# A change to a kernel

A Trainium2 kernel in raw Bass. Each change is traced through the code before it is run; then its result is given, and at the end why.

## The inputs

From the reference program:

~~~python
D_MODEL = 1024
BATCH = 1
SEQ = 256
DEPTH = 2
GRID_W = 64
CTX_LEN = 256
N_DIFF_HEADS = 6
DIFF_HEAD_DIM = 64
DIFF_V_DIM = 2 * DIFF_HEAD_DIM
N_FOURIER_GROUPS = 4
FOURIER_GROUP_DIM = 64
ATTN_QK_W = N_DIFF_HEADS * 2 * DIFF_HEAD_DIM
ATTN_V_W = N_DIFF_HEADS * DIFF_V_DIM
FOURIER_W = N_FOURIER_GROUPS * FOURIER_GROUP_DIM
EVEN_IN_W = 2 * ATTN_QK_W + ATTN_V_W + FOURIER_W
EVEN_MIX_W = ATTN_V_W + FOURIER_W
CONV_K = 3
N_EXPERTS = 16
EC_CAPACITY_FACTOR = 2
D_EXPERT = 1024
ROPE_BASE = 10000.0
Q_BLOCK = 128
EPS = 1e-6
N_EVEN = (DEPTH + 1) // 2
N_ODD = DEPTH // 2
DEPTH_2 = 1
N_MEM = 256
MIX_WIDTH = D_MODEL
M_HEADS = 4
M_WIDTH = MIX_WIDTH // 2
M_DV = M_WIDTH // M_HEADS
M_DK = M_DV // 2
CONV_K_2 = 4
CHUNK = 64
F_BIAS_LO = 3.0
F_BIAS_HI = 6.0
A_HEADS = 4
A_DV = 128
A_WIDTH = A_HEADS * A_DV
Q_LORA = 256
KV_LORA = 128
NOPE_DIM = 128
ROPE_DIM = 64
A_QK = NOPE_DIM + ROPE_DIM
ROPE_THETA = 10000.0
IN_COLS = sum(IN_SPLITS)
X_HEADS = 4
X_HD = 128
def setup_inputs(seed=0):
    out = dict(first_inputs(seed))
    for name, value in second_inputs(seed + 1).items():
        if name != "x":
            out[name + "_2"] = value
    return out
def setup_inputs(seed=0):
    import zlib
    import numpy as np
    out = dict(_drawn_inputs(seed))
    spreads = {}
    factors = {'norm_mix': 3.496,
     'norm_ffn': 4.217,
     'attn_q_norm': 8.0,
     'attn_k_norm': 8.0,
     'lam_k1': 4.058,
     'lam_q2': 4.459,
     'lam_k2': 6.682,
     'attn_subln': 5.81,
     'norm_mix_g_2': 2.934,
     'conv_b_2': 5.713,
     'b_igate_2': 197.112,
     'm_out_g_2': 29.011,
     'cq_norm_g_2': 7.738,
     'ckv_norm_g_2': 4.293,
     'qk_norm_q_2': 6.693,
     'qk_norm_k_2': 7.789,
     'a_out_g_2': 18.761,
     'norm_x_g_2': 8.0,
     'norm_mem_g_2': 8.0,
     'xq_norm_g_2': 8.0,
     'xk_norm_g_2': 8.0,
     'norm_ffn_g_2': 13.04}
    for name, (base, spread) in spreads.items():
        noise = np.random.default_rng([zlib.crc32(name.encode()), seed]).standard_normal(out[name].shape)
        drawn = base * np.exp(spread * noise) if base else spread * noise
        out[name] = __import__('jax').numpy.asarray(drawn.astype(out[name].dtype))
    for name, factor in factors.items():
        out[name] = (out[name] * factor).astype(out[name].dtype)
    return out
~~~

## The kernel

This version passes the check below. Parts that the changes do not touch are left out, as marked.

~~~python
from contextlib import ExitStack
import numpy as np
import concourse.bass as bass
from concourse import mybir
ALU = mybir.AluOpType
ACT = mybir.ActivationFunctionType
AX = mybir.AxisListType.X
F32 = mybir.dt.float32
F32R = mybir.dt.float32r
I32 = mybir.dt.int32
P = 128
D = 1024
SEQ = 256
TT = SEQ // P
KD = D // P
EPS = 1e-6
NEXP = 16
CAP = 2 * SEQ // NEXP
# ... lines 19 to 22 left out
LAM_INIT = 0.8 - 0.6
PI = float(np.pi)
TABLE = {}
# ... lines 26 to 32 stand in the diff
ROWS = {}
_at = 0
for _name, _n in (("norm_mix", 16), ("norm_ffn", 16), ("norm_mix_g_2", 8), ("norm_x_g_2", 8),
# ... lines 36 to 42 left out
def constant_table():
    t = np.zeros((P, TABLE_COLS), np.float32)
    def put(name, a):
        at, n = TABLE[name]
        t[:, at:at + n] = np.asarray(a, np.float64).reshape(-1, n)
    p = np.arange(P)
    put("ident", np.eye(P))
    put("rank", np.tile(np.arange(1, CAP + 1), (P, 1)))
    tok = p[:, None] + P * np.arange(TT)[None, :]
    inv = (np.float32(10000.0) ** (-np.arange(16, dtype=np.float32) / np.float32(16))).astype(np.float32)
    ar = (tok // 64).astype(np.float32)[..., None] * inv
    ac = (tok % 64).astype(np.float32)[..., None] * inv
    put("cos", np.cos(np.concatenate([ar, ar, ac, ac], -1).astype(np.float64)).reshape(P, 128))
    put("sin", np.sin(np.concatenate([-ar, ar, -ac, ac], -1).astype(np.float64)).reshape(P, 128))
    ang = 2 * np.pi * ((tok[..., None] * np.arange(SEQ)) % SEQ) / SEQ
    put("dft_cos", np.cos(ang).reshape(P, 512) / 128.0)
    put("dft_sin", np.sin(ang).reshape(P, 512) / 128.0)
    same = (p[:, None] // 64) == (p[None, :] // 64)
    ang = 2 * np.pi * ((p[:, None] % 64) * (p[None, :] % 64) % 64) / 64
    put("grp_cos", np.where(same, np.cos(ang), 0.0))
# ... lines 63 to 68 stand in the diff
    pick = np.zeros((P, 4, P))
    for h in range(4):
        pick[h, h] = 1.0
    put("pick", pick.reshape(P, 512))
    pick = np.zeros((P, 4, P))
    for j in range(4):
        pick[32 * j, j] = 1.0
    put("pick_ada", pick.reshape(P, 512))
    return t
class Signal:
    def __init__(self, sem):
        self.sem, self.given, self.taken = sem, 0, {}
    def give(self, ins):
        self.given += 1
        ins.then_inc(self.sem, 1)
        return self.given
    def take(self, eng, n=1):
        self.taken[eng.engine] = self.taken.get(eng.engine, 0) + n
        eng.wait_ge(self.sem, self.taken[eng.engine])
# ... lines 88 to 93 left out
def weight_units(w):
    units = []
    def rows(name, a, first, n):
# ... lines 97 to 104 left out
    def ada(l, ch):
        rows(f"ada{l}.{ch}", w["ada_w"][l][:, ch * D:(ch + 1) * D], 0, 4)
    for ch in (0, 1):
# ... lines 108 to 111 left out
    for ch in range(2, 6):
# ... lines 113 to 117 left out
    for ch in range(6):
# ... lines 119 to 142 left out
def build(nc, w, out):
    ctx = ExitStack()
    with ctx:
        def sb(name, shape, dt=F32):
            return ctx.enter_context(nc.sbuf_tensor(name, shape, dt))
        def sem(name):
            return ctx.enter_context(nc.semaphore(name))
        with nc.sbuf_tensor("ring_split", [P, SLOTS, UNIT], F32R) as ring_split:
            pass
        ring = sb("ring", [P, SLOTS, UNIT])
        table = sb("table", [P, TABLE_COLS])
        x = sb("x", [P, TT, D])
        xn = sb("xn", [P, TT, D])
        hT = sb("hT", [P, KD, SEQ])
        vec = sb("vec", [P, NROWS])
        cond = sb("cond", [P, KD, 32])
        ada_row = sb("ada_row", [P, 6, 256])
# ... lines 160 to 168 stand in the diff
        with nc.sbuf_tensor("scratch_split", [P, 13824], F32R) as scratch_split:
            pass
        scratch = sb("scratch", [P, 13824])
        def carve(base, kb, *shape, parts=P):
            n = int(np.prod(shape))
            at = int(kb * 256)
            v = base[0:parts, at:at + n]
            if len(shape) == 1:
                return v
            names = "abcd"[:len(shape)]
            return v.rearrange(f"p ({' '.join(names)}) -> p {' '.join(names)}",
                               **{c: s for c, s in zip(names, shape)})
        S = scratch[:, :]
        XN = xn[:, :, :].rearrange("p t d -> p (t d)")
        HT = hT[:, :, :].rearrange("p k s -> p (k s)")
        TB = table[:, :]
        GT = gate[:, :]
        def tab(name, *shape):
            at, n = TABLE[name]
            v = table[:, at:at + n]
            if not shape:
                return v
            names = "abcd"[:len(shape)]
            return v.rearrange(f"p ({' '.join(names)}) -> p {' '.join(names)}",
                               **{c: s for c, s in zip(names, shape)})
        ident = tab("ident")
        vec_rows, cond_rows = carve(S, 8, P), carve(S, 9, P, parts=16)
        cos1, sin1 = tab("cos", TT, 64), tab("sin", TT, 64)
        dft_cos, dft_sin = tab("dft_cos", TT, SEQ), tab("dft_sin", TT, SEQ)
        mask_q, mask_k = tab("mask_q", TT, SEQ), tab("mask_k", TT, SEQ)
        zeros = mask_k[:, 0, P:SEQ]
        pick, pick_ada = tab("pick", 4, P), tab("pick_ada", 4, P)
        st_at = [0]
        def stat(n):
# ... lines 203 to 205 left out
            return st[:, a:a + n]
        def vcol(name, k=0, n=1):
            at = ROWS[name][0] + k
            return vec[:, at:at + n]
# ... lines 210 to 215 stand in the diff
        f0 = carve(S, 30, TT, 256)
        k0T, q0T = carve(S, 32, HD, 512), carve(S, 44, HD, SEQ)
        spec, w0T = carve(S, 50, 2, 2, SEQ), carve(S, 6, 2, 4, P)
# ... lines 219 to 222 left out
        take_p, take_w = carve(S, 16, TT, NEXP, CAP), carve(S, 20, TT, NEXP, CAP)
        xs = carve(S, 24, KD, CAP)
        w_rep = carve(S, 25, TT, 4, CAP)
        silu_s, act_s = carve(S, 26, 256), carve(S, 27, 256)
        actT = carve(S, 28, 2, P)
        comb = carve(S, 29, SEQ)
        y_s = carve(S, 30, D)
        aff = carve(S, 35, TT, NEXP)
        affT = carve(S, 36, 2, SEQ, parts=16)
# ... lines 232 to 237 stand in the diff
        vm, og = carve(S, 9, TT, 4, 129), carve(S, 14, TT, 512)
        cq, ckv = carve(S, 18, TT, 256), carve(S, 20, TT, 128)
        kr = carve(S, 21, TT, 64)
        cqT, ckvT = carve(S, 22, 2, SEQ), carve(S, 24, 1, SEQ)
        qa, kv = carve(S, 25, TT, 768), carve(S, 31, TT, 1024)
        qmT, kmT = carve(S, 39, 4, SEQ, parts=64), carve(S, 43, 4, SEQ, parts=64)
        kaT, qaT = carve(S, 47, 4, SEQ), carve(XN, 0, 4, SEQ)
        qrT, krT = carve(GT, 0, 4, SEQ, parts=64), carve(S, 51, SEQ, parts=64)
        hm, oa = carve(S, 0, TT, 512), carve(S, 4, TT, 512)
        g_rows = carve(TB, TABLE["dft_cos"][0] / 256.0, 4, SEQ, parts=4)
        g_rows2 = carve(S, 24, 4, SEQ, parts=4)
        sq_t = carve(S, 20, 2, 512)
        trig = tab("cos", 2, TT, 32)
        trig_t = tab("sin", 2, TT, 32)
# ... lines 252 to 258 left out
        hid_hi, hid_lo = carve(SR, 24, 2, 2, SEQ), carve(SR, 28, 2, 2, SEQ)
        banks = [ctx.enter_context(nc.psum_tensor(f"bank{b}", [P, 512], F32)) for b in range(8)]
        landed = [sem(f"landed{s}") for s in range(SLOTS)]
# ... lines 262 to 268 stand in the diff
        def sig(name):
            if name not in signals:
                signals[name] = Signal(sem(name))
            return signals[name]
        place, turns, nxt, ada_open = {}, [0] * 8, [0], [True]
        def tile(pe, name, bank=None):
            if bank is None:
                if nxt[0] % 8 == 7 and ada_open[0]:
                    nxt[0] += 1
                bank = nxt[0] % 8
                nxt[0] += 1
            if turns[bank]:
                pe.wait_ge(free[bank], turns[bank])
            turns[bank] += 1
            assert name not in place, name
            place[name] = (bank, turns[bank])
            return banks[bank]
        def done(name, ins):
            ins.then_inc(full[place[name][0]], 1)
        def product(eng, name):
            b, n = place[name]
            eng.wait_ge(full[b], n)
            return banks[b]
        def copied(eng, name):
            b, n = place[name]
            eng.wait_ge(free[b], n)
        def empty(eng, name, ins):
            b, n = place[name]
            ins.then_inc(free[b], 1)
            eng.wait_ge(free[b], n)
# ... lines 299 to 349 left out
        MOE_READ = sem("moe_read")
        gathered, xs_scaled = sem("gathered"), sem("xs_scaled")
        xs_ready, rep_ready = sem("xs_ready"), sem("rep_ready")
        rep_turned, comb_ready = sem("rep_turned"), sem("comb_ready")
        silu_ready, act_ready = sem("silu_ready"), sem("act_ready")
        act_turned, actT_ready = sem("act_turned"), sem("actT_ready")
        y_left, y_right, combined = sem("y_left"), sem("y_right"), sem("combined")
# ... lines 357 to 387 left out
        def pe_ada(pe, l, ch, u):
# ... lines 389 to 393 left out
            for a in range(2):
                k = 2 * u + a
                for j in range(4):
                    mm = nc.tensor.matmul(T[32 * j:32 * j + 32, c0:c0 + 256], cond[:, k, :],
                                          W[:, a, j * 256:j * 256 + 256], start=(k == 0), stop=(k == 7))
            if u == 3 and ch % 2:
                done(name, mm)
                unit_done_with((f"ada{l}.{ch}", u), name)
            else:
                unit_done((f"ada{l}.{ch}", u), mm)
        def pe_ada_cols(pe, l, n):
            for c in ((0,), (1, 2))[n]:
                copied(pe, f"ada{l}.{c}")
            T = tile(pe, f"adaT{l}.{n}")
            for i in range(4):
                ch, b = 3 * n + i // 2, i % 2
# ... lines 410 to 418 stand in the diff
                done(f"gate{l}.{ch}.{n}", mm)
        def pe_attend(pe, name, n_it, keys, score, value, lag=1):
            def scores(i):
                T = tile(pe, f"{name}s{i}")
                mm = score(T, i)
                done(f"{name}s{i}", mm)
            def turn(i):
# ... lines 426 to 428 left out
                for b in range(keys(i)):
                    mm = nc.tensor.transpose(T[:, b * P:(b + 1) * P], e[:, b * P:(b + 1) * P], ident)
                done(f"{name}p{i}", mm)
# ... lines 432 to 447 left out
        def pe_split_unit(pe, p, n):
            sig("w_split").take(pe)
            release[seat[SPLIT_ORDER[p][n]]] = (sig("w_split").sem, sig("w_split").taken[pe.engine])
            return [z[n % 2].rearrange("p (k n) -> p k n", k=KD) for z in w_parts[p]]
        def pe_turned_split(pe, p, n, name, h, bank=None):
# ... lines 453 to 461 left out
            done(name, mm)
            b, c = place[name]
            unit_parts_read[p][n] = (full[b], c)
        def pe_natural_split(pe, p, n, name, h):
            hi, lo = pe_split_unit(pe, p, n)
            T = tile(pe, name)
            for t in range(TT):
                for k in range(KD):
                    for i, (ht, wt) in enumerate(((h[0], hi), (h[0], lo), (h[1], hi))):
                        mm = nc.tensor.matmul(T[:, t * 256:t * 256 + 256], ht[:, k, t * P:(t + 1) * P],
                                              wt[:, k, :], start=(k + i == 0), stop=(k == KD - 1 and i == 2))
            done(name, mm)
            b, c = place[name]
# ... lines 475 to 501 stand in the diff
            sig("take_ready").take(pe)
# ... lines 503 to 508 stand in the diff
                for k in range(KD):
                    for t in range(TT):
                        mm = nc.tensor.matmul(banks[2][:, k * CAP:(k + 1) * CAP], xn[:, t, k * P:(k + 1) * P],
                                              take_p[:, t, e, :], start=(t == 0), stop=(t == 1))
                mm.then_inc(gathered, 1)
                pe.wait_ge(xs_ready, e + (e0 + 1))
                for m in range(2):
                    for k in range(KD):
# ... lines 517 to 524 left out
                        if k % 2:
                            mm.then_inc(MOE_READ, 1)
                pe.wait_ge(rep_ready, e + (e0 + 1))
# ... lines 528 to 531 left out
                pe.wait_ge(act_ready, e + (e0 + 1))
                for b in range(2):
                    mm = nc.tensor.transpose(TR[:, b * P:(b + 1) * P], act_s[:, b * P:(b + 1) * P], ident)
                mm.then_inc(act_turned, 1)
                pe.wait_ge(actT_ready, e + (e0 + 1))
# ... lines 537 to 539 left out
                for n in range(2):
                    for b in range(2):
                        for j in range(4):
                            mm = nc.tensor.matmul(
                                Y[n][32 * j:32 * j + 32, :], actT[:, b, 32 * j:32 * j + 32],
                                ring[:, down[j][0], b * D + n * 512:b * D + (n + 1) * 512],
                                start=(b == 0), stop=(b == 1))
# ... lines 547 to 560 stand in the diff
            pe_turn_rows(pe, name, xn if src is None else src)
        @block.tensor
        def _(pe):
            pe.wait_ge(loads["ident"], 16)
            pe.wait_ge(loads["cond"], 32)
            T = tile(pe, "cond")
            done("cond", nc.tensor.transpose(T[:, 0:16], cond_rows[:, :], ident[0:16, 0:16]))
            copied(pe, "cond")
            for ch in (0, 1):
                for u in range(4):
                    pe_ada(pe, 0, ch, u)
                if ch == 0:
                    pe_turn_rows_after(pe, "nx")
            pe.wait_ge(loads["rows"], 16 * len(ROWS))
# ... lines 575 to 590 left out
            pe.wait_ge(loads["table"], 16)
# ... lines 592 to 716 left out
            for i in range(4):
                t, n = i // 2, i % 2
                T = tile(pe, f"ukv.{i}")
                done(f"ukv.{i}", nc.tensor.matmul(T[:, :], ckvT[:, 0, t * P:(t + 1) * P],
# ... lines 721 to 724 left out
            for i in range(4):
# ... lines 726 to 728 left out
                    mm = nc.tensor.matmul(T[:, 0:384], cqT[:, k, t * P:(t + 1) * P],
                                          W[:, k, n * 384:(n + 1) * 384], start=(k == 0), stop=(k == 1))
                done(f"uq.{i}", mm)
# ... lines 732 to 737 stand in the diff
                    for h in range(2):
                        mm = nc.tensor.matmul(T[0:64, h * SEQ:(h + 1) * SEQ], wqk_m[:, i, 2 * g + h, :],
                                              ucT[:, 2 * g + h, :], start=True, stop=True)
                    done(f"{name}{g}", mm)
# ... lines 742 to 826 left out
            for n, (name, u) in enumerate(FF_ORDER):
                if name == "ff1":
                    pe_turned_split(pe, 1, n, f"ff1.{u}", (h_hi, h_lo), bank=u % 4)
                else:
                    sig("w_split").take(pe)
                    release[seat[(name, u)]] = (sig("w_split").sem, sig("w_split").taken[pe.engine])
# ... lines 833 to 852 left out
        first = stat(4)
# ... lines 854 to 870 left out
        def _(v):
            V = nc.vector
            def step(ins):
                v_step.give(ins)
                v.wait_ge(v_step.sem, v_step.given)
            def give(name, ins):
                sig(name).give(ins)
                v.wait_ge(sig(name).sem, sig(name).given)
            def bc(ap, shape):
                return ap.to_broadcast(shape)
# ... lines 881 to 911 left out
            def head_norm0(src, t, g, rope):
# ... lines 913 to 916 left out
                step(V.tensor_tensor(b3, s3, bc(ss[:, 0:12].unsqueeze(2), [P, 12, 64]), ALU.mult))
                fin = V.tensor_tensor(s3, b3, bc(heads64[:, g:g + 1, :], [P, 12, 64]), ALU.mult)
                if rope:
                    step(fin)
                    step(V.tensor_tensor(a3, s3, bc(cos1[:, t:t + 1, :], [P, 12, 64]), ALU.mult))
                    s5, b5 = (z.rearrange("p (g s d) -> p g s d", s=2, d=16) for z in (src, tmp_b))
                    sn = sin1[:, t, :].rearrange("p (h s d) -> p h s d", s=2, d=16)
                    for s in range(2):
                        for q in range(2):
                            ins = V.tensor_tensor(b5[:, q::2, s, :], s5[:, q::2, 1 - s, :],
                                                  bc(sn[:, q:q + 1, s, :], [P, 12, 16]), ALU.mult)
                    step(ins)
# ... lines 929 to 934 stand in the diff
                empty(v, f"ada{l}.{c}", V.tensor_tensor(row, T[:, :].rearrange("p (a n) -> p a n", a=2), row, ALU.add))
            def ada_cols(l, n):
                T = product(v, f"adaT{l}.{n}")[:, :].rearrange("p (q b j r) -> p q b j r", q=2, b=2, j=4)
# ... lines 938 to 942 left out
                for c, sub in (((0, 0), (1, 1)) if n == 0 and l == 0 else ((0, 2 * n),)):
                    ins = V.scalar_tensor_tensor(out=gain[:, l, sub, :], in0=ada_col[:, 2 * l + c, 2 * n + 1, :],
                                                 scalar=1.0, in1=vcol(("norm_mix", "norm_ffn")[n], 8 * l, 8),
                                                 op0=ALU.add, op1=ALU.mult)
                give("gain_ready", ins)
            def residual(name, n, gated, last, part=None, between=None):
                tmp = carve(S, 42, TT, 256)
                for u in range(n):
                    xs_ = x[:, :, u * 256:(u + 1) * 256]
                    if part is not None:
                        buf, parts = part
# ... lines 954 to 958 left out
                    if gated is not None:
                        for c in gated:
                            copied(v, c)
                        gt = gate[:, u * 256:(u + 1) * 256].unsqueeze(1)
                        if part is not None:
                            empty(v, f"{name}.{u}", V.tensor_tensor(buf, T, buf, ALU.add))
                            step(V.tensor_tensor(tmp, buf, bc(gt, [P, 2, 256]), ALU.mult))
                        else:
                            empty(v, f"{name}.{u}", V.tensor_tensor(tmp, T, bc(gt, [P, 2, 256]), ALU.mult))
                        give(last, V.tensor_tensor(xs_, xs_, tmp, ALU.add))
                    else:
                        ins = V.tensor_tensor(xs_, xs_, T, ALU.add)
                        empty(v, f"{name}.{u}", ins)
                        give(last, V.tensor_copy(st[:, 255:256], ident[:, 0:1]))
                        if between is not None and u == 1:
                            between()
# ... lines 975 to 984 stand in the diff
                give("aff_ready", V.tensor_tensor(aff, lg_n, bc(soft[:, 0:2].unsqueeze(2), [P, 2, 16]), ALU.mult))
                T = product(v, f"affT{l}")
                empty(v, f"affT{l}", V.tensor_copy(affT[:, 0, :], T[0:16, 0:SEQ]))
                for r in range(CAP // 8):
                    step(V.max(best[0:16, :], affT[:, r % 2, :]))
                    step(V.match_replace(affT[:, 1 - r % 2, :], best[0:16, :], affT[:, r % 2, :], -1.0))
                step(V.tensor_scalar(chosen, affT[:, 0, :], 0.0, None, ALU.is_lt))
                step(V.tensor_tensor_scan(affT[:, 1, :], chosen, chosen, 0.0, ALU.add, ALU.bypass))
# ... lines 993 to 1003 stand in the diff
                    if not first:
                        v.wait_ge(MOE_READ, e * 12 + 12 * e0)
                    v.wait_ge(gathered, e + (e0 + 1))
                    V.tensor_tensor(xs, banks[2][:, 0:256].rearrange("p (k c) -> p k c", k=KD),
                                    bc(gain[:, l, 2, :].unsqueeze(2), [P, KD, CAP]), ALU.mult).then_inc(xs_scaled, 1)
                    v.wait_ge(xs_scaled, e + (e0 + 1))
                    V.tensor_tensor(xs, xs, bc(ada_col[:, 2 * l, 2, :].unsqueeze(2), [P, KD, CAP]),
                                    ALU.add).then_inc(xs_ready, 1)
                    if isinstance(e, int):
                        for t in range(TT):
                            ins = V.tensor_tensor(take_w[:, t, :, :], take_p[:, t, :, :],
                                                  bc(aff[:, t, :].unsqueeze(2), [P, NEXP, CAP]), ALU.mult)
                        step(ins)
                    if not first:
                        v.wait_ge(rep_turned, e + e0)
                    for j in range(4):
                        ins = V.tensor_copy(w_rep[:, :, j, :], take_w[:, :, e, :])
# ... lines 1021 to 1027 stand in the diff
                    if not first:
# ... lines 1029 to 1052 stand in the diff
                v.wait_ge(landed[q], 16 * filled)
                sig("w_hi").take(v)
                give("w_split", V.tensor_tensor(lo[n % 2], ring[:, q, :], hi[n % 2], ALU.subtract))
            v.wait_ge(loads["x"], 16)
            norm_rows(x, xn)
            v.wait_ge(loads["ctx"], 16)
            norm_rows(ctx_raw, ctx_n, ss_ctx)
            v.wait_ge(loads["ada"], 192)
            ada(0, 0)
# ... lines 1062 to 1064 left out
            turned("nx", hT, modulation(0, 0), (0, 2))
            turned("nc", hcT, modulation(0, 1), (0, 2))
            for u in range(9):
# ... lines 1068 to 1073 left out
                if u == 2:
                    v.wait_ge(loads["small"], 16 * N_SMALL)
# ... lines 1076 to 1082 left out
                if u == 2:
                    v.wait_ge(loads["table"], 16)
# ... lines 1085 to 1094 left out
            v.wait_ge(loads["ada1"], 192)
# ... lines 1096 to 1177 left out
                ins = V.tensor_scalar(ang[:, t, :], tab("inv_freq"), pos_f[:, t:t + 1], None, ALU.mult)
# ... lines 1179 to 1390 left out
            for b in range(4):
                t, n = b // 2, b % 2
                T = product(v, f"ff2.{b}")
                xs_ = x[:, t, n * 512:(n + 1) * 512]
                give("out_ready", V.tensor_tensor(xs_, xs_, T[:, :], ALU.add))
        @block.scalar
        def _(s):
            A = nc.scalar
            def step(ins):
                s_step.give(ins)
                s.wait_ge(s_step.sem, s_step.given)
# ... lines 1402 to 1404 left out
                sig("squares_ready").give(ins)
                scaled(src, junk, stats)
            def scaled(src, dst, stats):
# ... lines 1408 to 1418 stand in the diff
                scaled(x, xn, ss)
            def roots(stats, n):
                sig("mean_ready").take(s)
                sig("root_ready").give(A.activation(stats[:, 0:n], stats[:, 0:n], ACT.Sqrt))
            def turned(name, dst, mod, tiles, k0=0):
                for b in tiles:
                    T = product(s, f"{name}.{b}")
                    for i in range(2):
# ... lines 1427 to 1429 left out
                        if sh is None:
                            ins = A.activation(dst[:, k, :], src, ACT.Copy, scale=g)
                        else:
                            ins = A.activation(dst[:, k, :], src, ACT.Identity, bias=sh, scale=g)
                    empty(s, f"{name}.{b}", ins)
            def gate_out(l, ch):
                for n in range(2):
                    T = product(s, f"gate{l}.{ch}.{n}")
# ... lines 1438 to 1448 stand in the diff
                    s.wait_ge(MOE_READ, e * 12 + (12 * e0 + 8))
                    if not first:
                        s.wait_ge(act_ready, e + e0)
# ... lines 1452 to 1461 stand in the diff
                if l == 1:
                    s.wait_ge(loads["mem"], 16)
                    s.wait_ge(MOE_READ, 12 * (2 * NEXP - 1) + 2)
                    squares(mem_raw, mem_n, ss_ctx)
            def round_weights(p, n):
# ... lines 1467 to 1470 left out
                sig("w_hi").give(A.copy(w_parts[p][0][n % 2], ring[:, q, :]))
            s.dma_start(cond_rows[0:8, :], w["c"].rearrange("a (k p) -> (a k) p", p=P)).then_inc(loads["cond"], 16)
            s.dma_start(cond_rows[8:16, :], w["c_ctx"].rearrange("(k p) -> k p", p=P)).then_inc(loads["cond"], 16)
            s.dma_start(ident, w["constants"][:, 0:P]).then_inc(loads["ident"], 16)
            s.dma_start(x[:, :, :], w["x"][0].rearrange("(t p) d -> p t d", p=P)).then_inc(loads["x"], 16)
            s.dma_start(ctx_raw, w["ctx"][0].rearrange("(t p) d -> p t d", p=P)).then_inc(loads["ctx"], 16)
# ... lines 1477 to 1487 left out
            s.wait_ge(loads["x"], 16)
            squares(x, xn)
            s.wait_ge(loads["ctx"], 16)
# ... lines 1491 to 1493 left out
            s.dma_start(table[:, rest], w["constants"][:, rest]).then_inc(loads["table"], 16)
# ... lines 1495 to 1527 left out
            for i in range(2 * HD + 1):
# ... lines 1529 to 1537 left out
                if i >= 1:
# ... lines 1539 to 1542 left out
                    empty(s, f"aT{n}", A.copy(w0T[:, n % 2, :, :].rearrange("p b c -> p (b c)"), T[:, :]))
            sig("gain_ready").take(s, 2)
            def part_out(name, u, dst):
                T = product(s, f"{name}.{u}")[:, :].rearrange("p (t n) -> p t n", t=2)
                empty(s, f"{name}.{u}", A.copy(dst[:, :, u * 256:(u + 1) * 256], T))
# ... lines 1548 to 1551 left out
            part_out("out0f", 2, part0)
            part_out("out0f", 3, part0)
            turned("o0T", hT, lambda k: (subln, None), (1,))
# ... lines 1555 to 1561 stand in the diff
                copied(s, f"n1.{half.start // 2}")
                sig("h_hi").give(A.copy(h1_hi[:, half, :], hT[:, half, :]))
            round_weights(0, 1)
            for n, (part, u) in enumerate(CONV_ORDER[:14]):
                if part == "conv_c":
                    T = product(s, f"conv_c.{u}")
                    empty(s, f"conv_c.{u}", A.copy(cgT[:, 2 * u:2 * u + 2, :].rearrange("p k s -> p (k s)"), T[:, :]))
                if part == "conv_b":
                    copied(s, f"conv_b.{u}")
# ... lines 1571 to 1577 stand in the diff
            turned("nm", memT, plain("norm_mem_g_2"), (1, 3))
            for u in range(2):
                T = product(s, f"in2.{u}")[:, :].rearrange("p (k s) -> p k s", k=2)
                empty(s, f"in2.{u}", A.copy(u_pad[:, 2 * u:2 * u + 2, 3:SEQ + 3], T))
# ... lines 1582 to 1585 left out
            step(A.activation(g_rows2[:, 1, :], g_rows2[:, 0, :], ACT.Exp, scale=-1.0))
            sig("softplus_ready").give(A.activation(g_rows2[:, 2, :], g_rows2[:, 1, :], ACT.Ln, bias=1.0))
            def keys_values(u):
                T = product(s, f"kvx.{u}")[:, :].rearrange("p (t n) -> p t n", t=2)
                dst, c = (kx, vx)[u // 2], (u % 2) * 256
                empty(s, f"kvx.{u}", A.copy(dst[:, :, c:c + 256], T))
# ... lines 1592 to 1631 left out
            def attend(name):
                keys, _ = ATT[name]
                for i in range(9):
                    if i < 8:
# ... lines 1636 to 1640 left out
                        ins = A.activation(att_e[:, i % 2, 0:n], src, ACT.Exp, bias=amax[:, i % 2:i % 2 + 1],
                                           scale=SC2[name], accum_out=asum[:, i:i + 1])
# ... lines 1643 to 1673 left out
            for n, (name, u) in enumerate(FF_ORDER):
# ... lines 1675 to 1682 left out
                if name == "ff1":
# ... lines 1684 to 1686 left out
                    sig("hid_hi").give(A.copy(hid_hi[:, u % 2, :, :], hid[:, u % 2, :, :]))
        @block.gpsimd
        def _(g):
            for name, a in ROW_SOURCES(w).items():
                at, n = ROWS[name]
                g.dma_start(vec_rows[at:at + n, :], a).then_inc(loads["rows"], 16)
            g.wait_ge(landed[7], 16)
            small = []
            for i, name in enumerate(("attn_q_norm", "attn_k_norm")):
                small.append((heads64[:, i, :], w[name].to_broadcast([P, 64])))
            for i, name in enumerate(("qk_norm_q_2", "qk_norm_k_2")):
# ... lines 1698 to 1707 stand in the diff
            small.append((pos_i[:, 1:2], w["positions_2"][:, P:SEQ].rearrange("a p -> p a")))
# ... lines 1709 to 1714 stand in the diff
                before = seating(g)[2]
                if AHEAD <= g < SLOTS:
                    sp.wait_ge(landed[g - AHEAD], 16)
                if g >= SLOTS:
                    sp.wait_ge(*release[before])
            sp.wait_ge(loads["cond"], 32)
            sp.wait_ge(loads["ident"], 16)
            for item in units:
                if item in ("moe0", "moe1"):
                    l = int(item[-1])
                    g0, e0 = seat[item], NEXP * l
                    mats = [w[n][l] for n in ("moe_w_gate", "moe_w_up", "moe_w_down")]
                    def load_expert(e, s):
                        rows = mats[s // 4][e, (s % 4) * 256:(s % 4 + 1) * 256, :] if isinstance(e, int) else \
                            mats[s // 4][e][(s % 4) * 256:(s % 4 + 1) * 256, :]
                        q = expert_slot(l, s)[0]
                        sp.dma_start(ring[:, q, :].rearrange("p (a n) -> p a n", a=2),
                                     rows.rearrange("(a p) n -> p a n", p=P)).then_inc(landed[q], 16)
# ... lines 1733 to 1737 left out
                    with sp.Fori(1, NEXP) as e:
                        for s in range(SLOTS):
                            sp.wait_ge(MOE_READ, e * 12 + (12 * (e0 - 1) + s + 1))
# ... lines 1741 to 1743 left out
                    if l == 1:
                        sp.wait_ge(*release[g0 + SLOTS * (NEXP - 1)])
# ... lines 1746 to 1752 left out
                sp.dma_start(ring[:, q, 0:a * b].rearrange("p (a b) -> p a b", a=a),
                             src if len(src.shape) == 3 else src.unsqueeze(1)).then_inc(landed[q], 16)
            sp.wait_ge(sig("out_ready").sem, 4)
            sp.dma_start(out[0].rearrange("(t p) d -> p t d", p=P), x[:, :, :]).then_inc(stored, 16)
            sp.wait_ge(stored, 16)
def _two_pi():
    rest, parts = 2 * np.pi, []
    for bits in (9, 11):
        q = 2.0 ** (np.floor(np.log2(abs(rest))) - bits + 1)
        c = np.floor(rest / q) * q
        parts.append(float(c))
# ... lines 1764 to 1770 stand in the diff
    def rows(a):
        names = "abc"[:len(a.shape) - 1]
        return a.rearrange(f"{' '.join(names)} (k p) -> ({' '.join(names)} k) p", p=P)
    src = {n: rows(w[n]) for n in ROWS if n not in ("q_nope", "k_nope")}
# ... lines 1775 to 1777 left out
_INS = ["x", "c", "ctx", "c_ctx", "ada_w", "ada_b", "norm_mix", "norm_ffn", "attn_w_in", "attn_q_norm",
        "attn_k_norm", "lam_q1", "lam_k1", "lam_q2", "lam_k2", "attn_subln", "attn_w_out", "conv_w_in",
        "conv_w", "conv_w_out", "router_w", "moe_w_gate", "moe_w_up", "moe_w_down", "mem_2", "positions_2",
        "norm_mix_g_2", "w_in_2", "conv_w_2", "conv_b_2", "wq_m_2", "wk_m_2", "b_igate_2", "b_fgate_2",
# ... lines 1782 to 1798 left out
~~~

## The check

Each version is built for the chip and then run in the instruction-level simulator with its race detector on. The run must end, and the outputs must be finite and agree with the reference within bounds. A version can fail by a data race, a semaphore race, a deadlock, NaN or inf, wrong values, a read of memory that it has not written, or a refusal by the build. The simulator fills memory that was never written with NaN and refuses most reads of bytes that still belong to an earlier tile.

## Change 1, to the kernel above

~~~diff
--- before.py
+++ after.py
@@ -26,7 +26,7 @@
 _at = 0
 for _name, _n in (("ident", 128), ("rank", CAP), ("cos", 128), ("sin", 128),
                   ("dft_cos", 512), ("dft_sin", 512), ("grp_cos", 128), ("grp_nsin", 128),
-                  ("inv_freq", 32), ("mask_q", 512), ("mask_k", 512), ("pick", 512), ("pick_ada", 512)):
+                  ("inv_freq", 32), ("fold", 16), ("mask_q", 512), ("mask_k", 512), ("pick", 512), ("pick_ada", 512)):
     TABLE[_name] = (_at, _n)
     _at += _n
 TABLE_COLS = _at
@@ -63,6 +63,7 @@
     put("grp_nsin", np.where(same, -np.sin(ang), 0.0))
     step = (np.arange(0, 64, 2, dtype=np.float32) / np.float32(64)).astype(np.float32)
     put("inv_freq", np.tile(np.float32(1.0) / (np.float32(10000.0) ** step), (P, 1)))
+    put("fold", np.arange(16)[None, :] == (p % 32)[:, None])
     other = np.arange(SEQ)
     put("mask_q", np.where(other <= tok[..., None], 0.0, MASKED).reshape(P, 512))
     put("mask_k", np.where(tok[..., None] <= other, 0.0, MASKED).reshape(P, 512))
@@ -160,9 +161,8 @@
         ada_col = sb("ada_col", [P, 3, 4, KD])
         gain = sb("gain", [P, 2, 3, KD])
         gate = sb("gate", [P, D])
-        router = sb("router", [P, 2, KD, NEXP])
+        router = sb("router", [P, 2, KD, 32])
         heads64 = sb("heads64", [P, 8, 64])
-        wqk_m = sb("wqk_m", [P, 2, 4, 64])
         gate_bias = sb("gate_bias", [4, 2])
         pos_i = sb("pos_i", [P, TT], I32)
         st = sb("st", [P, 256])
@@ -210,6 +210,7 @@
         ctx_n = carve(S, 0, TT, D)
         ctx_raw = carve(S, 10, TT, D)
         hcT = carve(S, 44, KD, SEQ)
+        wqk_m = ada_row[:, 0:2, :].rearrange("p i (h e) -> p i h e", h=4)
         ada_rows = {0: [ada_row[:, 2 * c:2 * c + 2, :] for c in range(3)],
                     1: [carve(S, kb, 2, 256) for kb in (16, 50, 52)]}
         q0, k0, v0 = carve(S, 0, TT, 768), carve(S, 6, 4, 768), carve(S, 18, 4, 768)
@@ -232,6 +233,7 @@
         chosen, order = carve(S, 38, SEQ, parts=16), carve(S, 39, SEQ, parts=16)
         order_n = carve(S, 40, TT, NEXP)
         lg_n = carve(S, 40.5, TT, NEXP)
+        lg_parts = carve(S, 43, SEQ)
         cgT, cu = carve(S, 0, KD, SEQ), carve(S, 8, KD, SEQ + 2)
         zc, zg = carve(S, 17, KD, SEQ), carve(S, 25, KD, SEQ)
         u_pad, ucT = carve(S, 0, 4, SEQ + 3), carve(S, 5, 4, SEQ)
@@ -262,7 +264,7 @@
         unit_read = sem("unit_read")
         full = [sem(f"full{b}") for b in range(8)]
         free = [sem(f"free{b}") for b in range(8)]
-        loads = {n: sem(f"load_{n}") for n in ("table", "ident", "x", "ctx", "rows", "cond", "ada", "ada1", "small", "mem")}
+        loads = {n: sem(f"load_{n}") for n in ("table", "ident", "x", "ctx", "rows", "cond", "ada", "ada1", "small", "mem", "qk_maps")}
         stored = sem("stored")
         v_step, s_step, p_step = Signal(sem("v_step")), Signal(sem("s_step")), Signal(sem("p_step"))
         signals = {}
@@ -410,9 +412,9 @@
                 mm = nc.tensor.transpose(T[:, i * P:(i + 1) * P],
                                          ada_rows[l][ch // 2][:, ch % 2, b * P:(b + 1) * P], ident)
             done(f"adaT{l}.{n}", mm)
-        def pe_gate(pe, l, ch):
+        def pe_gate(pe, l, ch, at=(None, None)):
             for n in range(2):
-                T = tile(pe, f"gate{l}.{ch}.{n}")
+                T = tile(pe, f"gate{l}.{ch}.{n}", bank=at[n])
                 for j in range(2):
                     mm = nc.tensor.matmul(T[:, j * 256:j * 256 + 256], pick_ada[:, 2 * n + j, :],
                                           ada_rows[l][ch // 2][:, ch % 2, :], start=True, stop=True)
@@ -475,27 +477,30 @@
             unit_parts_read[p][n] = (full[b], c)
         def pe_moe(pe, l):
             pe_turn_rows_after(pe, f"nf{l}")
-            T = tile(pe, f"lgn{l}")
+            T = tile(pe, f"lgp{l}", bank=0)
+            for k in range(KD):
+                if k % 2 == 0:
+                    copied(pe, f"nf{l}.{k // 2}")
+                j = k % 4
+                mm = nc.tensor.matmul(T[32 * j:32 * j + 32, 0:SEQ], router[:, l, k, :], hT[:, k, :],
+                                      start=(k < 4), stop=(k >= 4))
+            done(f"lgp{l}", mm)
+            copied(pe, f"lgp{l}")
+            T = tile(pe, f"lgn{l}", bank=1)
             for t in range(TT):
-                for k in range(KD):
-                    if t == 0 and k % 2 == 0:
-                        copied(pe, f"nf{l}.{k // 2}")
-                    mm = nc.tensor.matmul(T[:, t * NEXP:(t + 1) * NEXP], hT[:, k, t * P:(t + 1) * P],
-                                          router[:, l, k, :], start=(k == 0), stop=(k == KD - 1))
+                mm = nc.tensor.matmul(T[:, t * NEXP:(t + 1) * NEXP], lg_parts[:, t * P:(t + 1) * P], tab("fold"),
+                                      start=True, stop=True)
             done(f"lgn{l}", mm)
             sig("aff_ready").take(pe)
-            T = tile(pe, f"affT{l}")
+            T = tile(pe, f"affT{l}", bank=0)
             for t in range(TT):
                 mm = nc.tensor.transpose(T[0:16, t * P:(t + 1) * P], aff[:, t, :], ident)
             done(f"affT{l}", mm)
-            pe_gate(pe, l, 5)
+            pe_gate(pe, l, 5, (2, 3))
             for b in range(4):
-                T = tile(pe, f"moe_acc{l}.{b}", bank=4 + b)
-                mm = nc.tensor.matmul(T[:, :], zeros[:, :], table[:, 0:512], start=True, stop=False,
-                                      skip_group_check=True)
-                done(f"moe_acc{l}.{b}", mm)
+                tile(pe, f"moe_acc{l}.{b}", bank=4 + b)
             sig("order_ready").take(pe)
-            T = tile(pe, f"ord{l}", bank=0)
+            T = tile(pe, f"ord{l}", bank=1)
             for t in range(TT):
                 mm = nc.tensor.transpose(T[:, t * 16:t * 16 + 16], order[:, t * P:(t + 1) * P], ident[0:16, 0:16])
             done(f"ord{l}", mm)
@@ -503,6 +508,7 @@
             for b in range(4):
                 if turns[b]:
                     pe.wait_ge(free[b], turns[b])
+                product(pe, f"moe_acc{l}.{b}")
             e0 = NEXP * l
             GU, TR, Y = banks[0], banks[1], banks[2:4]
             with pe.Fori(0, NEXP) as e:
@@ -547,14 +553,12 @@
                             if n == 1 and b == 1:
                                 mm.then_inc(MOE_READ, 1)
                 pe.wait_ge(comb_ready, e + (e0 + 1))
-                pe.wait_ge(y_left, e + (e0 + 1))
-                pe.wait_ge(y_right, e + (e0 + 1))
-                for t in range(TT):
-                    for n in range(2):
-                        mm = nc.tensor.matmul(banks[4 + 2 * t + n][:, :], comb[:, t * P:(t + 1) * P],
-                                              y_s[:, n * 512:(n + 1) * 512], start=False, stop=False,
-                                              skip_group_check=True)
-                mm.then_inc(combined, 1)
+                for n in range(2):
+                    pe.wait_ge((y_left, y_right)[n], e + (e0 + 1))
+                    for t in range(TT):
+                        nc.tensor.matmul(banks[4 + 2 * n + t][:, :], comb[:, t * P:(t + 1) * P],
+                                         y_s[:, n * 512:(n + 1) * 512], start=False, stop=False,
+                                         skip_group_check=True).then_inc(combined, 1)
         def pe_turn_rows_after(pe, name, src=None):
             sig("xn_ready").take(pe)
             sig("xn2_ready").take(pe)
@@ -732,6 +736,7 @@
             unit_done_with(("uq", 0), "uq.3")
             for k in range(4):
                 sig("uc_ready").take(pe)
+            pe.wait_ge(loads["qk_maps"], 32)
             for i, name in enumerate(("qm", "km")):
                 for g in range(2):
                     T = tile(pe, f"{name}{g}")
@@ -929,6 +934,7 @@
                     fin = V.tensor_tensor(s3, a3, b3, ALU.add)
                 give("rope_ready", fin)
             give("cond_clear", V.memset(cond[:, :, :], 0.0))
+            give("router_clear", V.memset(router[:, :, :, :], 0.0))
             def ada(l, c):
                 T = product(v, f"ada{l}.{c}")
                 row = ada_rows[l][c]
@@ -975,10 +981,11 @@
             def moe(l):
                 norm_rows(x, xn, ss, 4)
                 turned(f"nf{l}", hT, modulation(l, 2), (0, 2))
+                T = product(v, f"lgp{l}")
+                empty(v, f"lgp{l}", V.tensor_copy(lg_parts, T[:, 0:SEQ]))
                 T = product(v, f"lgn{l}")[:, 0:32].rearrange("p (t e) -> p t e", t=2)
                 step(V.tensor_reduce(soft[:, 0:2], T, AX, ALU.max))
                 empty(v, f"lgn{l}", V.tensor_tensor(lg_n, T, bc(soft[:, 0:2].unsqueeze(2), [P, 2, 16]), ALU.subtract))
-                sig("router_in").give(V.tensor_copy(st[:, 254:255], ident[:, 0:1]))
                 sig("router_exp").take(v)
                 step(V.tensor_reduce(soft[:, 2:4], lg_n, AX, ALU.add))
                 step(V.reciprocal(soft[:, 0:2], soft[:, 2:4]))
@@ -993,11 +1000,16 @@
                 give("order_ready", V.tensor_tensor(order, affT[:, 1, :], chosen, ALU.mult))
                 T = product(v, f"ord{l}")
                 empty(v, f"ord{l}", V.tensor_copy(order_n, T[:, 0:32].rearrange("p (t e) -> p t e", t=2)))
-                rank = bc(tab("rank").unsqueeze(1), [P, NEXP, CAP])
-                for t in range(TT):
-                    ins = V.tensor_tensor(take_p[:, t, :, :], bc(order_n[:, t, :].unsqueeze(2), [P, NEXP, CAP]),
-                                          rank, ALU.is_equal)
-                give("take_ready", ins)
+                def take(e, n):
+                    rank = bc(tab("rank").unsqueeze(1), [P, n, CAP])
+                    for t in range(TT):
+                        ins = V.tensor_tensor(take_p[:, t, e:e + n, :],
+                                              bc(order_n[:, t, e:e + n].unsqueeze(2), [P, n, CAP]), rank, ALU.is_equal)
+                    return ins
+                give("take_ready", take(0, 2))
+                give("take_ready", take(2, NEXP - 2))
+                for n in range(2):
+                    copied(v, f"gate{l}.5.{n}")
                 e0 = NEXP * l
                 def expert(e):
                     first = isinstance(e, int) and l == 0
@@ -1021,7 +1033,7 @@
                     ins.then_inc(rep_ready, 1)
                     v.wait_ge(rep_turned, e + (e0 + 1))
                     if not first:
-                        v.wait_ge(combined, e + e0)
+                        v.wait_ge(combined, e * 4 + 4 * e0)
                     V.tensor_copy(comb, banks[1][:, 256:512]).then_inc(comb_ready, 1)
                     v.wait_ge(silu_ready, e + (e0 + 1))
                     v.wait_ge(MOE_READ, e * 12 + (12 * e0 + 8))
@@ -1029,24 +1041,22 @@
                         v.wait_ge(act_turned, e + e0)
                     V.tensor_tensor(act_s, banks[0][:, 256:512], silu_s, ALU.mult).then_inc(act_ready, 1)
                     v.wait_ge(MOE_READ, e * 12 + (12 * e0 + 12))
-                    V.tensor_copy(y_s[:, 512:1024], banks[3][:, :]).then_inc(y_right, 1)
+                    V.tensor_tensor(y_s[:, 0:512], banks[2][:, :], gate[:, 0:512], ALU.mult).then_inc(y_left, 1)
+                    V.tensor_tensor(y_s[:, 512:1024], banks[3][:, :], gate[:, 512:1024], ALU.mult).then_inc(y_right, 1)
                 expert(0)
                 with v.Fori(1, NEXP) as e:
                     expert(e)
                 if l == 1:
                     v.wait_ge(loads["mem"], 16)
                     norm_rows(mem_raw, mem_n, ss_ctx)
-                for n in range(2):
-                    copied(v, f"gate{l}.5.{n}")
-                v.wait_ge(combined, e0 + NEXP)
-                tmp = carve(S, 42, 2, 512)
                 for b in range(4):
-                    t, n = b // 2, b % 2
-                    T = banks[4 + b]
-                    empty(v, f"moe_acc{l}.{b}", V.tensor_tensor(tmp[:, b % 2, :], T[:, :],
-                                                                gate[:, n * 512:(n + 1) * 512], ALU.mult))
+                    n, t = b // 2, b % 2
+                    v.wait_ge(combined, 4 * (e0 + NEXP - 1) + b + 1)
                     xs_ = x[:, t, n * 512:(n + 1) * 512]
-                    give("x_ready", V.tensor_tensor(xs_, xs_, tmp[:, b % 2, :], ALU.add))
+                    ins = V.tensor_tensor(xs_, xs_, banks[4 + b][:, :], ALU.add)
+                    ins.then_inc(free[place[f"moe_acc{l}.{b}"][0]], 1)
+                for b in range(4):
+                    copied(v, f"moe_acc{l}.{b}")
             def rest_of_weights(p, n):
                 q, filled, _ = seating(seat[SPLIT_ORDER[p][n]])
                 hi, lo = w_parts[p]
@@ -1408,11 +1418,17 @@
                 roots(stats, 2)
                 sig("scale_ready").take(s)
                 sig("xn2_ready").give(A.activation(dst[:, 1, :], src[:, 1, :], ACT.Copy, scale=stats[:, 1:2]))
-            def squares_of_x(parts):
+            def load_table(func):
+                A.activation(st[:, 250:251], ident[:, 0:1], func)
+            def squares_of_x(parts, updated=None):
+                load_table(ACT.Sqrt)
                 for i in range(4):
-                    sig("x_ready").take(s)
+                    if updated:
+                        copied(s, f"{updated}.{i}")
+                    else:
+                        sig("x_ready").take(s)
                     n = D // parts
-                    for t, c in ([(0, i), (1, i)] if parts == 4 else [(i // 2, i % 2)]):
+                    for t, c in ([(0, i), (1, i)] if parts == 4 else [(i % 2, i // 2)]):
                         ins = A.activation(xn[:, t, c * n:(c + 1) * n], x[:, t, c * n:(c + 1) * n], ACT.Square,
                                            accum_out=pieces[:, t, c:c + 1])
                 sig("squares_ready").give(ins)
@@ -1438,11 +1454,16 @@
                     empty(s, f"gate{l}.{ch}.{n}", A.copy(gate[:, n * 512:(n + 1) * 512], T[:, :]))
             def moe(l):
                 squares_of_x(4)
+                load_table(ACT.Exp)
                 turned(f"nf{l}", hT, modulation(l, 2), (1, 3))
-                sig("router_in").take(s)
+                for b in range(4):
+                    bank, n = place[f"moe_acc{l}.{b}"]
+                    s.wait_ge(free[bank], n - 1)
+                    A.activation(banks[bank][:, :], table[:, 0:512], ACT.Copy, scale=0.0).then_inc(full[bank], 1)
                 copied(s, f"lgn{l}")
                 sig("router_exp").give(A.activation(lg_n, lg_n, ACT.Exp))
                 gate_out(l, 5)
+                load_table(ACT.Silu)
                 e0 = NEXP * l
                 def expert(e):
                     first = isinstance(e, int) and l == 0
@@ -1452,10 +1473,6 @@
                     A.activation(silu_s, banks[0][:, 0:256], ACT.Silu).then_inc(silu_ready, 1)
                     s.wait_ge(act_turned, e + (e0 + 1))
                     A.copy(actT.rearrange("p b c -> p (b c)"), banks[1][:, 0:256]).then_inc(actT_ready, 1)
-                    s.wait_ge(MOE_READ, e * 12 + (12 * e0 + 12))
-                    if not first:
-                        s.wait_ge(combined, e + e0)
-                    A.copy(y_s[:, 0:512], banks[2][:, :]).then_inc(y_left, 1)
                 expert(0)
                 with s.Fori(1, NEXP) as e:
                     expert(e)
@@ -1555,7 +1572,7 @@
             moe(0)
             s.wait_ge(MOE_READ, 12 * NEXP)
             round_weights(0, 0)
-            squares_of_x(2)
+            squares_of_x(2, "moe_acc0")
             gate_out(1, 2)
             for half in (slice(0, 4), slice(4, 8)):
                 turned("n1", hT, modulation(1, 0), (half.start // 2 + 1,))
@@ -1571,7 +1588,7 @@
                     sig("zg_hi").give(A.copy(zg_hi[:, 2 * u:2 * u + 2, :], zg[:, 2 * u:2 * u + 2, :]))
                 round_weights(0, n + 2)
             moe(1)
-            squares_of_x(2)
+            squares_of_x(2, "moe_acc1")
             sig("angle_ready").take(s)
             sig("trig_ready").give(A.activation(trig, trig, ACT.Sin))
             turned("n2", hT, plain("norm_mix_g_2"), (1, 3))
@@ -1698,10 +1715,9 @@
                 small.append((heads64[:, 2 + i, :], w[name][:, P:192].to_broadcast([P, 64])))
             for i, name in enumerate(("lam_q1", "lam_k1", "lam_q2", "lam_k2")):
                 small.append((heads64[:, 4 + i, :], w[name].to_broadcast([P, 64])))
+            sig("router_clear").take(g)
             for l in range(2):
-                small.append((router[:, l, :, :], w["router_w"][l].rearrange("(k p) e -> p k e", p=P)))
-            for i, name in enumerate(("wq_m_2", "wk_m_2")):
-                small.append((wqk_m[:, i, :, :], w[name][0].rearrange("h d e -> d h e")))
+                small.append((router[:, l, :, 0:NEXP], w["router_w"][l].rearrange("(k p) e -> p k e", p=P)))
             small.append((gate_bias[:, 0:1], w["b_igate_2"].rearrange("a h -> h a")))
             small.append((gate_bias[:, 1:2], w["b_fgate_2"].rearrange("a h -> h a")))
             small.append((pos_i[:, 0:1], w["positions_2"][:, 0:P].rearrange("a p -> p a")))
@@ -1709,6 +1725,10 @@
             assert len(small) == N_SMALL
             for dst, src in small:
                 g.dma_start(dst, src, allow_slow_non_contiguous=True).then_inc(loads["small"], 16)
+            product(g, "adaT0.0")
+            for i, name in enumerate(("wq_m_2", "wk_m_2")):
+                g.dma_start(wqk_m[:, i, :, :], w[name][0].rearrange("h d e -> d h e"),
+                            allow_slow_non_contiguous=True).then_inc(loads["qk_maps"], 16)
         @block.sync
         def _(sp):
             def room(g):
@@ -1764,7 +1784,7 @@
         rest -= c
     return parts + [float(np.float32(rest))]
 TWO_PI = _two_pi()
-N_SMALL = 16
+N_SMALL = 14
 AHEAD = 3
 TAIL = 8
 def ROW_SOURCES(w):
~~~

### Trace

1. Hunks, in diff order.
- Table: adds `fold` (16 columns, `col == p % 32`); later offsets move through `TABLE`.
- `router` grows to 32 columns per k. `wqk_m` becomes a view of `ada_row[:, 0:2, :]`. `lg_parts` sits at scratch 43 to 44 KiB. A new load semaphore `qk_maps` appears.
- `pe_gate` takes fixed banks. In `pe_moe`: `lgp` in bank 0 (four 32-row column tiles), `lgn` bank 1, `affT` bank 0, gates banks 2 and 3, `ord` bank 1. The zeroing matmuls of banks 4 to 7 are gone.
- Combine: `combined` now counts 4 per expert; accumulator bank is `4 + 2 * n + t`.
- PE waits `qk_maps` at 32.
- V: `router_clear`, a copy of `lgp`, `router_in` removed, `take_ready` given twice, gate wait moved ahead of the experts, gate folded into `y_s`, x updated straight from banks 4 to 7.
- ACT: `load_table`, `squares_of_x(parts, updated)`, zeroing of banks 4 to 7, `y_left` copy removed.
- GpSimd: router DMA after `router_clear`, `wqk_m` DMAs after `adaT0.0`; `N_SMALL` is 14.

2. Is the split router product right? k runs 0 to 7, j = k % 4, so quadrant j gets k = j with `start=True` and k = j + 4 with `stop=True`. Four groups share bank 0, but the Trainium skill's PSUM page puts the start flag's clear at bank times written quadrant, so they do not disturb each other. Each operand `router[:, l, k, :]` is 32 wide, so all 128 rows are written. `fold` sums rows j*32 + e over j into column e. The padding columns 16 to 31 are written by `V.memset(router[:, :, :, :], 0.0)`, and `sig("router_clear").take(g)` precedes the DMAs into `0:NEXP`.

3. `lg_parts`: V writes it, `empty(v, "lgp…")` follows, and PE reads it after `copied(pe, f"lgp{l}")`. A visible earlier user of 42 to 44 KiB, the residual's `tmp`, is V's own and ends before `norm_rows`. Other tenants in the left-out lines cannot be judged.

4. `wqk_m` over `ada_row`: who last reads rows 0:2? `ada_rows[0][0]` holds channels 0 and 1, and `pe_ada_cols(pe, 0, 0)` transposes ch = 0, 0, 1, 1 into `adaT0.0`. `product(g, "adaT0.0")` waits for that. Later channels use rows 2 to 5. Two DMAs give 32, which PE awaits before `qm0`. Shape 256 = 4 × 64 fits. The small list is 2 + 2 + 4 + 2 + 2 + 2 = 14.

5. Accumulator zeroing: ACT waits `free[bank] >= n - 1`, writes `ACT.Copy, scale=0.0`, and gives `full[bank]` number n. PE passes `product(pe, f"moe_acc{l}.{b}")` before the experts. With `start=False` the first y product either adds to 0 or overwrites; zero is the seed safe either way by the PSUM page. The ident and table bytes read by ACT had PE's load waits before many products that ACT consumes earlier.

6. Combine counts. In expert e, PE waits `y_left` then issues two increments, then `y_right` and two more: 4 per expert. V's guard for `comb` at e = 1, l = 0 is 4, at e = 15 is 60; at l = 1, e = 0 it is 64. Those match. `y_s` is overwritten after that same guard. The end waits are 61, 62, 63, 64 for b = 0 to 3, in the PE's product order n = 0: t = 0, 1, then n = 1, matching `n, t = b // 2, b % 2`. ACT's `squares_of_x(2, …)` uses `(i % 2, i // 2)`, the same block. Banks 2 and 3 are read by V before PE passes `y_right`, so the next gather into bank 2 is covered.

7. `load_table` writes `st[:, 250:251]` on ACT alone, and between calls ACT itself passes waits that follow from its own later instructions, such as those in `empty`. Whether `stat` ever hands out that column is in left-out lines.

8. `take_ready`. V now does:
`give("take_ready", take(0, 2))`
`give("take_ready", take(2, NEXP - 2))`
so two increments per layer. On PE the unchanged line between the hunks is a single `sig("take_ready").take(pe)`. The hunk at 475 ends at old line 501 and the next starts at 503, so nothing else was added. The version before gave one per layer and passed, so no hidden second take per layer can exist; it would have hung.

9. Values, layer 0: PE waits 1, V's first give is 1. Gather e = 0 reads `take_p[:, t, 0, :]`, written by then. Is e = 2 safe without a second wait? PE must first pass `pe.wait_ge(xs_ready, e + (e0 + 1))` for e = 0, and V reaches that only after its second give completed. So layer 0 holds, and the counter stands at 2.

10. Layer 1: `taken` goes from 1 to 2, so PE waits `take_ready >= 2`. That value was reached by layer 0's second give. The wait passes at once, although layer 1's gives are 3 and 4. Does another wait order PE after V's new `take_p`?
- `free[1] >= turns[1]`: given by `empty(v, f"ord{l}", …)`, which precedes `take(0, 2)` in V.
- `free[0]`: `affT` copy on V, earlier still.
- `free[2]`, `free[3]`: `gate_out` on ACT.
- `full[4..7]`: ACT's zeroing, before `router_exp`.
None follows the `is_equal` writes. The next PE wait on V, `xs_ready`, comes after the gather.

11. So in layer 1, once `order_n` is copied, V starts two `tensor_tensor` writes into `take_p[:, t, 0:2, :]` while PE may already be reading `take_p[:, t, 0, :]` for `banks[2]`. No semaphore joins them. The bytes at 16 to 20 KiB also served `zc` and others in between, so a gather that gets ahead takes stale values in expert 0. Later experts are protected through `xs_ready`.

12. Could it rather be a semaphore race? All increments of `take_ready` come from V in order, and the threshold 2 is met by one fixed increment; it is merely the wrong one. The fault lies in the memory access. No cycle of waits appears: PE waits too little, not too much.

13. Forecast: layer 0 should run through. In layer 1 the gather for expert 0 is unordered against V's writes of `take_p` on every schedule, which the race detector should report before any comparison of outputs; wrong values would be the result behind it.

Verdict before the run: it fails with a data race (chance of passing: 4 in 100).

### Result

The version failed with a data race.

~~~text
RaceCondition: Single-core race (core 0)
READ(scratch) without proper synchronization with prior op WRITE(scratch) which is DVE instruction #534, but this READ is only synchronized with DVE instructions through #533.
Prior Instruction I-5588 : DVE TensorTensor wait:S[free1]>=23 out=[dt.float32@scratch_set+4096:[[13824, 128], [1, 64]]] in=[dt.float32@scratch_set+10240:[[13824, 128], [1, 2], [0, 32]], dt.float32@table_set+128:[[3792, 128], [0, 2], [1, 32]]] op=AluOpType.is_equal 
Current Instruction I-2373 :  PE Matmult out=[dt.float32@bank2_set:[[512, 128], [1, 32]]] in=[dt.float32@scratch_set:R[PE_tmp_2371][[13824, 128], [1, 32]], dt.float32@xn_set:[[2048, 128], [1, 128]]] start_tensor_calc=True stop_tensor_calc=False tile_size=(128, 128) tile_position=(0, 0) 
~~~

## Trying a fix

Steps 8 to 11 found it: the message's PE matmul reads `take_p` at scratch+4096 while ordered only through DVE #533, before write #534 of `take(0, 2)`. A repair must leave one `take_ready` per layer; making the second give a `step` keeps the early gather, unlike `take(pe, 2)`.

~~~diff
--- before.py
+++ after.py
@@ -1008,5 +1008,5 @@
                     return ins
                 give("take_ready", take(0, 2))
-                give("take_ready", take(2, NEXP - 2))
+                step(take(2, NEXP - 2))
                 for n in range(2):
                     copied(v, f"gate{l}.5.{n}")
~~~

The layer waits of 1 and 2 now match gives 1 and 2, each made by `take(0, 2)`. The gathers of experts 0 and 1 read only those columns. Expert 2 comes after `xs_ready` of earlier experts, which V gives after the `step`, so the other columns are covered. Apart from `v_step`, which counts one more per layer, no count elsewhere changes. The remaining risk is a fault after layer 1's first gather, in left-out tenants of the moved buffers or in `wqk_m`; layer 0's sound run makes that small. Chance of passing: 88 in 100.

The patched version passed the check.

The pass confirms that one `take_ready` give per layer closes the race, and that the early gather is sound in the check; the patched version was not run on a chip. The patch cures the fault. It keeps the split `take` and V's own wait after the second part, now on `v_step`, so it gives up no part of the change. One `take_ready` give per layer is not the only repair, as "must" in the try has it: with both gives kept, a take of 2 on PE would also close the race, but it would hold the first gather until all of `take_p` is written.

## Why change 1 failed

The rule comes from the code: `Signal.take` raises the engine's awaited value by `n`, one unless the call says otherwise, and `give` raises the semaphore by one, so a give that one call of `moe` leaves untaken can satisfy the take of the next call. Before the change, one give per layer stood on the last `is_equal` write, and PE's one take waited for it.

A chip is exposed too: the overview of the Trainium skill calls unsynced concurrent access a real hazard, and expert 0 could gather with stale `take_p` (not run).

The trace in hindsight. The forecast was right. Steps 8 to 11 decided it. The message does not print the layer; layer 1 follows from the counts, and it confirms step 10's finding that the `free[1]` wait stops short of the `is_equal` writes.

Recounted: 14 loads, guards 4, 60 and 64, layer 0 end waits 61 to 64, `take_p` at 16 to 20 KiB.

Step 3's other tenants and step 7's column 250 rested on left-out lines. The patched version's pass makes the router, `wqk_m`, zeroing and `combined` edits acceptable to the check, since the patch leaves them alone; a simulator pass says nothing of the chip.

To carry over. When one signal is split into two gives, recount the takes on the consumer over every call of the enclosing function: a surplus give in the first layer satisfies the second layer's wait before its data exist.
